# A change to a kernel

A Trainium2 kernel in raw Bass. Each change is traced through the code before it is run; then its result is given, and at the end why.

## The inputs

From the reference program:

~~~python
D_MODEL = 1024
BATCH = 1
SEQ = 1024
DEPTH = 2
DEC_BATCH = 1
DEC_SEQ = 1024
PAST_LEN = 128
N_MIXERS = 2
HEAD_DIM = 64
N_HEADS_A = 16
DILATIONS = ((128, 1), (512, 4), (2048, 16))
N_DIL = len(DILATIONS)
DIL_BLOCK_Q = 64
N_BUCKETS = 32
T5_MAX_DISTANCE = 1024
N_HEADS_B = 16
GRID_W = 64
NA_KH = 8
NA_KW = 16
NA_COL_BLOCK = 16
NA_KEY_COLS = NA_COL_BLOCK + NA_KW
N_GROUPS = 4
EXPERTS_PER_GROUP = 8
N_EXPERTS = N_GROUPS * EXPERTS_PER_GROUP
TOP_K = 2
D_EXPERT = 512
ALPHA = (2 * DEPTH) ** 0.25
BETA = (8 * DEPTH) ** -0.25
N_A_LAYERS = (DEPTH + 1) // 2
N_B_LAYERS = DEPTH // 2
LN_EPS = 1e-5
NEG_INF = -1e30
kernel_name = "hybrid_dilated_neighbourhood_hmoe_encoder"
_drawn_inputs = setup_inputs
def setup_inputs(seed: int = 0) -> dict:
    key = jax.random.key(seed)
    ks = jax.random.split(key, 17)
    f32 = jnp.float32
    def nrm(k, shape, scale):
        return jax.random.normal(k, shape, f32) * scale
    da = N_HEADS_A * HEAD_DIM
    db = N_HEADS_B * HEAD_DIM
    return {
        "x_prompt": nrm(ks[0], (BATCH, SEQ, D_MODEL), 1.0),
        "x_sample": nrm(ks[1], (DEC_BATCH, DEC_SEQ, D_MODEL), 1.0),
        "t5_table": nrm(ks[2], (N_BUCKETS, N_HEADS_A), 0.5),
        "w_qkv_a": nrm(ks[3], (N_A_LAYERS, D_MODEL, N_DIL * 3 * da), D_MODEL ** -0.5),
        "w_o_a": nrm(ks[4], (N_A_LAYERS, da, D_MODEL), BETA * da ** -0.5),
        "w_qkv_b": nrm(ks[5], (N_B_LAYERS, D_MODEL, 3 * db), D_MODEL ** -0.5),
        "w_o_b": nrm(ks[6], (N_B_LAYERS, db, D_MODEL), BETA * db ** -0.5),
        "rpb_b": nrm(ks[7], (N_B_LAYERS, N_HEADS_B, 2 * NA_KH - 1, 2 * NA_KW - 1), 0.5),
        "ln_g": 1.0 + nrm(ks[8], (DEPTH, 2, D_MODEL), 0.02),
        "ln_b": nrm(ks[9], (DEPTH, 2, D_MODEL), 0.02),
        "w_rg": nrm(ks[10], (DEPTH, D_MODEL, N_GROUPS), D_MODEL ** -0.5),
        "b_rg": nrm(ks[11], (DEPTH, N_GROUPS), 0.01),
        "w_re": nrm(ks[12], (DEPTH, D_MODEL, N_EXPERTS), D_MODEL ** -0.5),
        "b_re": nrm(ks[13], (DEPTH, N_EXPERTS), 0.01),
        "w1": nrm(ks[14], (DEPTH, N_EXPERTS, D_MODEL, D_EXPERT), D_MODEL ** -0.5),
        "w3": nrm(ks[15], (DEPTH, N_EXPERTS, D_MODEL, D_EXPERT), D_MODEL ** -0.5),
        "w2": nrm(ks[16], (DEPTH, N_EXPERTS, D_EXPERT, D_MODEL), BETA * D_EXPERT ** -0.5),
    }
def setup_inputs(seed=0):
    import zlib
    import numpy as np
    out = dict(_drawn_inputs(seed))
    spreads = {}
    factors = {'t5_table': 2.685, 'b_rg': 7.175, 'b_re': 6.652}
    for name, (base, spread) in spreads.items():
        noise = np.random.default_rng([zlib.crc32(name.encode()), seed]).standard_normal(out[name].shape)
        drawn = base * np.exp(spread * noise) if base else spread * noise
        out[name] = __import__('jax').numpy.asarray(drawn.astype(out[name].dtype))
    for name, factor in factors.items():
        out[name] = (out[name] * factor).astype(out[name].dtype)
    return out
~~~

## The kernel

This version passes the check below. Parts that the changes do not touch are left out, as marked.

~~~python
from contextlib import ExitStack, contextmanager
import math
import numpy as np
import concourse.bass as bass
from concourse import mybir
F32 = mybir.dt.float32
F32R = mybir.dt.float32r
BF16 = mybir.dt.bfloat16
I32 = mybir.dt.int32
U32 = mybir.dt.uint32
ALU = mybir.AluOpType
ACT = mybir.ActivationFunctionType
AX = mybir.AxisListType
P = 128
D = 1024
KC = D // P
# ... lines 17 to 21 left out
HALF = 512
HEADS = 16
HD = 64
# ... lines 25 to 50 left out
W13_PIECES = 8
# ... lines 52 to 131 left out
    def sem(name):
        taken.append(nc.alloc_semaphore(f"{tag}_{name}"))
        return taken[-1]
# ... lines 135 to 139 left out
def project_qkv(nc, tag, x, w, ident, classes, qT, kT, v, clear=(), bias=None, late=None):
    with ExitStack() as ctx:
        def sb(name, shape, dt=F32):
            return ctx.enter_context(nc.sbuf_tensor(f"{tag}_{name}", shape, dt))
        sem = ctx.enter_context(phase_semaphores(nc, tag))
        n_g = len(classes)
        PASSES = SEQ // HALF
        KH = KC // 2
        COLS = HALF // 2
        PRODUCTS = 7
# ... lines 150 to 162 left out
        x_hi = sb("x_hi", [P, PRODUCTS, KH, HALF], F32R)
        x_lo = sb("x_lo", [P, PRODUCTS, KH, HALF], F32R)
# ... lines 165 to 171 left out
        ps_x = ctx.enter_context(nc.psum_tensor(f"{tag}_ps_x", [P, 2, KH, P], F32))
# ... lines 173 to 276 left out
        with nc.Block() as block:
            @block.gpsimd
            def _(pool):
# ... lines 280 to 333 left out
                def norm_late_rows():
                    pool.memset(late_power[:], -0.5).then_inc(late_ready, 1)
                    pool.wait_ge(x_turned, TILES_OF_PASS)
# ... lines 337 to 355 left out
                if bias:
                    diagonal_bias()
                    pool.wait_ge(x_turned, TILES_OF_PASS)
# ... lines 359 to 363 left out
                if clear:
                    zeros = x_rows[:, 0, 0, 0:2 * P]
                    pool.wait_ge(x_turned, ALL_TILES)
# ... lines 367 to 375 left out
            def _(sp):
                def load_x(c):
# ... lines 378 to 382 left out
                    if x_before(c) is not None:
                        sp.wait_ge(x_turned, x_before(c) + 1)
# ... lines 385 to 400 left out
                def store_result(n, m, u):
# ... lines 402 to 414 left out
                    def store_parts(part, joined, done):
                        part = part[:, u, :].rearrange("c (r i) -> c r i", r=r)
                        if joined:
                            sp.dma_start(rows[HD:3 * HD], part).then_inc(done, 16)
                        else:
                            sp.dma_start(rows[0:HD], part[0:HD]).then_inc(done, 16)
                            sp.dma_start(rows[3 * HD:4 * HD], part[HD:P]).then_inc(done, 16)
# ... lines 422 to 454 left out
            def _(pe):
                def turn(c):
# ... lines 457 to 463 left out
                    for k in range(KH):
                        done = pe.transpose(ps_x[:, c % 2, k, :], x_place(c)[:, 0, bass.ts(k, P)], ident[:])
                    done.then_inc(x_turned, 1)
                def product(p):
# ... lines 468 to 473 left out
                    for u in range(2):
# ... lines 475 to 482 left out
                        for piece in range(1 if kind < 2 else 2):
                            out = bank if kind < 2 else bank[:, bass.ts(piece, COLS)]
                            for k in range(KH):
                                if kind < 2:
                                    own, all_ = bass.ts(u, P), slice(0, HALF)
                                    parts = ((w_hi[:, slot, k, own], x_hi[:, m, k, all_]),
                                             (w_hi[:, slot, k, own], x_lo[:, m, k, all_]),
                                             (w_lo[:, slot, k, own], x_hi[:, m, k, all_]))
                                else:
                                    toks = bass.ts(2 * u + piece, P)
                                    parts = ((x_hi[:, m, k, toks], w_hi[:, slot, k, :]),
                                             (x_hi[:, m, k, toks], w_lo[:, slot, k, :]),
                                             (x_lo[:, m, k, toks], w_hi[:, slot, k, :]))
# ... lines 496 to 520 left out
            def scale_of(kind):
                return HD ** -0.5 if kind == 0 else 1.0
            @block.scalar
            def _(act):
                def w_high(p):
# ... lines 526 to 536 left out
                    act.activation(w_hi[:, p % W_RING], src, ACT.Copy).then_inc(w_hi_done, 1)
                def x_high(c):
# ... lines 539 to 541 left out
                    act.wait_ge(x_turned, c + 1)
                    act.activation(x_hi[:, m, :, bass.ts(t, P)], ps_x[:, c % 2], ACT.Copy).then_inc(x_hi_done, 1)
                def begin(p, u):
# ... lines 545 to 553 left out
                    for row, col in (((0, 0), (1, 1)), ((1, 0),), ((0, 1),))[m]:
                        act.activation(result(row, col, u), ps_out[:, (2 * p + u) % BANKS, :], ACT.Copy
                                       ).then_inc(begun, 1)
                def late_sum(i):
# ... lines 558 to 562 left out
                    act.activation(late_unused, late_rows[i % LATE_RING], ACT.Copy, accum_out=late_total[:, i % 2]
# ... lines 564 to 571 left out
                def finish(p):
# ... lines 573 to 577 left out
                    for u in range(2):
# ... lines 579 to 588 left out
                        act.activation(in_class_order(r, stage[:, u, :].bitcast(F32R), True),
                                       in_class_order(r, result(seq, side, u), False), ACT.Copy, scale=scale_of(kind)
# ... lines 591 to 616 left out
            def _(dve):
                def w_sum(p):
# ... lines 619 to 627 left out
                    dve.tensor_tensor(w_whole[:], w_raw[:, raw_of(n, first_block)],
                                      w_raw[:, raw_of(n, second)], ALU.add if sign > 0 else ALU.subtract
                                      ).then_inc(w_summed, 1)
                def w_low(p):
# ... lines 632 to 635 left out
                    dve.tensor_tensor(w_lo[:, p % W_RING], whole, w_hi[:, p % W_RING].bitcast(F32), ALU.subtract
                                      ).then_inc(w_lo_done, 1)
                def x_low(c):
                    h, m, t = x_tile(c)
                    dve.wait_ge(x_hi_done, c + 1)
                    dve.tensor_tensor(x_lo[:, m, :, bass.ts(t, P)], ps_x[:, c % 2],
                                      x_hi[:, m, :, bass.ts(t, P)].bitcast(F32), ALU.subtract).then_inc(x_lo_done, 1)
                def add(out, a, b, op):
                    dve.tensor_tensor(out, a, b, op).then_inc(added, 1)
                def gather_parts(p, u):
# ... lines 646 to 650 left out
                    if m in (1, 2):
# ... lines 652 to 655 left out
                        add(result(1, 1, u), result(1, 1, u), result(row, col, u),
                            (ALU.subtract, ALU.add)[m - 1])
                        return
                    dve.wait_ge(out_done, 2 * p + u + 1)
                    if m in (4, 5):
                        if m == 5:
                            dve.wait_ge(added, adds_before(p - 1) + 2 * u + 1)
                        add(result(0, 0, u), result(0, 0, u), bank, (ALU.add, ALU.subtract)[m - 4])
# ... lines 664 to 677 left out
                    dve.sem_inc(completed, 1)
                def low_parts(p):
# ... lines 680 to 685 left out
                    for u in range(2):
# ... lines 687 to 690 left out
                        dve.scalar_tensor_tensor(
                            out=in_class_order(r, stage_lo[:, u, :].bitcast(F32R), True),
                            in0=in_class_order(r, result(row, col, u), False), scalar=scale_of(kind),
                            in1=in_class_order(r, stage[:, u, :], True), op0=ALU.mult, op1=ALU.subtract
# ... lines 695 to 788 left out
V_COLS = 2 * HD + 2
LOW = 2 * (HD + 1)
B_COLS = 3 * KEYS + 2 * KEYS + P
W_PARTS = 4
WK = KC // W_PARTS
def diagonal_tiles():
    every = slice(0, P)
    masked = REL - REACH - HD
    out = [(every, slice(0, REACH), 0, masked), (every, slice(REACH, KEYS), 0, REL),
           (every, slice(KEYS, 2 * KEYS), 0, REL - REACH),
           (every, slice(2 * KEYS, 3 * KEYS - REACH), 0, REL - REACH),
           (every, slice(3 * KEYS - REACH, 3 * KEYS), 0, masked)]
    for u in range(2):
        out.append((every, slice((3 + u) * KEYS, (4 + u) * KEYS), 1, REL - P * u))
    out.append((every, slice(5 * KEYS, 5 * KEYS + P), 2, REL))
# ... lines 804 to 811 left out
class MergeInputs:
    ROWS_OF_TILE = 2 * 25 * V_COLS // 2
    def __init__(self, ctx, nc, tag, n_g, w_o, split):
        self.sem = ctx.enter_context(phase_semaphores(nc, tag))
# ... lines 816 to 818 left out
        if split:
            self.wo_hi = ctx.enter_context(nc.sbuf_tensor(f"{tag}_wo_hi", [P, KC, D], F32R))
            self.wo_lo = ctx.enter_context(nc.sbuf_tensor(f"{tag}_wo_lo", [P, KC, D], F32R))
# ... lines 822 to 825 left out
    def part(self, i):
        return slice(WK * i, WK * i + WK)
# ... lines 828 to 841 left out
def dilated_attention(nc, ident, scratch, merge):
# ... lines 843 to 852 left out
    for t in range(SEQ_TILES):
        r, half = t % 4, t // 4
        jobs.append(dict(g=1, t=t, nk=KEYS, bias=(3 + half) * KEYS, chunk=V0[1] + 2 * r,
                         q=slice(half * HALF + r * P, half * HALF + r * P + P), k=lambda x, r=r: of_class(x, 4, r)))
# ... lines 857 to 861 left out
    with ExitStack() as ctx:
        def sb(name, shape, dt=F32):
            return ctx.enter_context(nc.sbuf_tensor(f"da_{name}", shape, dt))
        sem = ctx.enter_context(phase_semaphores(nc, "da"))
# ... lines 866 to 886 left out
        turned = sem("turned")
# ... lines 888 to 895 left out
        with nc.Block() as block:
# ... lines 897 to 901 left out
            def top_rows(g, head):
                to, of = (slice(HD * high_place(kind, head), HD * high_place(kind, head) + HD) for kind in (1, 0))
                return q_top[to, g, head, :].bitcast(F32R), q_cross[of, g, head, :]
            def v_loads(u):
                hp, s = units[u]
                own, to = bass.ts(hp, P), slice(1, 1 + P)
                v0 = scratch.v[s * N_DIL, :, own].rearrange("(c u p) n -> u p c n", u=2, p=HD)
                out = [(v_two[HD:P, s, 0:SEQ_TILES, to], v0[0]), (v_two[0:HD, s, 1:SEQ_TILES + 1, to], v0[1])]
# ... lines 910 to 963 left out
            def _(pool):
                for i, (pad, value) in enumerate((
                        (k_parts[:, 0, :, 0:REACH], 0.0), (k_parts[:, 0, :, REACH + SEQ:K_PAD], 0.0),
                        (v_two[0:HD, :, 0, :], 0.0), (v_two[HD:P, :, SEQ_TILES, :], 0.0),
# ... lines 968 to 983 left out
            def _(pe):
# ... lines 985 to 1001 left out
                def transposes(j):
# ... lines 1003 to 1007 left out
                    for head in range(2):
                        for c in range(nc_):
                            done = pe.transpose(ps_t[:, j % 2, head * nc_ + c, :],
                                                prob[:, j % 2, head, bass.ts(c, P)], ident[:])
                    done.then_inc(turned, 1)
                def outputs(j):
# ... lines 1014 to 1020 left out
                    for head in range(2):
                        own = slice((HD + 1) * head, (HD + 1) * head + HD + 1)
                        for c in range(nc_):
                            for side in range(2):
                                rows_of = bass.ts(side, HD)
                                done = pe.matmul(ps_o[rows_of, j % 2, own], probT[:, j % 4, head * nc_ + c, rows_of],
                                                 v_two[:, u % 2, job["chunk"] + c, own], start=(c == 0),
                                                 stop=(c == nc_ - 1), tile_position=(0, HD * side))
# ... lines 1029 to 1042 left out
            def _(dve):
                dve.memset(q_top[HD:P, :, 0, :], 0.0).then_inc(q_zeroed, 1)
                dve.memset(q_top[0:HD, :, 1, :], 0.0).then_inc(q_zeroed, 1)
                def add_bias(j):
# ... lines 1047 to 1055 left out
                    dve.sem_inc(stepped, 1)
# ... lines 1057 to 1073 left out
            def _(act):
# ... lines 1075 to 1078 left out
                def exps(j):
                    u, n, job = work[j]
                    for head in range(2):
                        act.wait_ge(biased, 2 * j + head + 1)
                        if head == 0 and j >= 2:
                            act.wait_ge(turned, j - 1)
# ... lines 1085 to 1087 left out
                def copy(j):
                    u, n, job = work[j]
                    act.wait_ge(turned, j + 1)
# ... lines 1091 to 1093 left out
                    act.activation(probT[:, j % 4, 0:m, :], ps_t[:, j % 2, 0:m, :], ACT.Copy
# ... lines 1095 to 1109 left out
def merge_and_norm(nc, tag, inputs, x, gain, shift, w_rg, b_rg, w_re, b_re, ident, logits, scratch):
# ... lines 1111 to 1117 left out
    with ExitStack() as ctx:
        def sb(name, shape, dt=F32):
            return ctx.enter_context(nc.sbuf_tensor(f"{tag}_{name}", shape, dt))
        def ps(name, shape):
            return ctx.enter_context(nc.psum_tensor(f"{tag}_{name}", shape, F32))
        sem = inputs.sem
        if inputs.split:
            wo_hi, wo_lo = inputs.wo_hi, inputs.wo_lo
        else:
            wo_hi = sb("wo_hi", [P, KC, D], F32R)
            wo_lo = sb("wo_lo", [P, KC, D], F32R)
        wr = sb("wr", [P, KC, P])
# ... lines 1130 to 1139 left out
        oT_hi = sb("oT_hi", [P, 2, KC, P], F32R)
        oT_lo = sb("oT_lo", [P, 2, KC, P], F32R)
# ... lines 1142 to 1149 left out
        x1T = sb("x1T", [P, KC, P])
        ps_o = ps("ps_o", [P, 2, 4, P])
        ps_x = ps("ps_x", [P, 2, 4, P])
        ps_h = ps("ps_h", [P, H_BANKS, HALF])
        ps_l = ps("ps_l", [P, P])
# ... lines 1155 to 1174 left out
        def spread(w):
            return by_pair(w).unsqueeze(3).to_broadcast([P, PAIRS, 2, HD])
        with nc.Block() as block:
# ... lines 1178 to 1205 left out
            def _(pe):
                def turn_o(t):
                    pe.wait_ge(merges, t + 1)
                    for h in range(2):
                        if t:
                            pe.wait_ge(o_lo, 2 * (t - 1) + h + 1)
                        for k in range(4):
                            done = pe.transpose(ps_o[:, h, k, :], merged[:, t % 2, bass.ts(4 * h + k, P)], ident[:])
                        done.then_inc(o_turned, 1)
                def project(t, h):
# ... lines 1216 to 1219 left out
                    for k in range(KC):
# ... lines 1221 to 1228 left out
                        for m, (stationary, moving) in enumerate(parts):
                            done = pe.matmul(ps_h[:, bank, :], stationary, moving, start=(k == 0 and m == 0),
                                             stop=(k == KC - 1 and m == 2))
                    done.then_inc(projected, 1)
                def turn_x(t):
                    pe.wait_ge(x1_done, t + 1)
                    for h in range(2):
                        if t:
                            pe.wait_ge(x1T_done, 2 * (t - 1) + h + 1)
                        for k in range(4):
                            done = pe.transpose(ps_x[:, h, k, :], x1[:, t % 2, bass.ts(4 * h + k, P)], ident[:])
                        done.then_inc(x1_turned, 1)
                def route(t):
# ... lines 1242 to 1246 left out
                    for k in range(KC):
                        done = pe.matmul(ps_l[:], x1T[:, k, :], wr[:, k, :], start=(k == 0), stop=(k == KC - 1))
# ... lines 1249 to 1263 left out
            def _(act):
# ... lines 1265 to 1268 left out
                def scale(t):
                    if n_g > 1 and t >= ACT_FROM:
                        act.wait_ge(weighted, t + 1)
                        for g in (0, 2):
                            for head in range(HEADS):
                                rows = heads(t % 2, g)[:, head // 2, head % 2, :]
                                done = act.activation(rows, rows, ACT.Copy, scale=weight[:, g, head:head + 1])
                        done.then_inc(scaled, 1)
                def hi(t):
                    for h in range(2):
# ... lines 1279 to 1281 left out
                        act.activation(oT_hi[:, t % 2, 4 * h:4 * h + 4, :], ps_o[:, h], ACT.Copy).then_inc(o_hi, 1)
                def copy_x(t):
                    for h in range(2):
# ... lines 1285 to 1287 left out
                        act.activation(x1T[:, 4 * h:4 * h + 4, :], ps_x[:, h], ACT.Copy).then_inc(x1T_done, 1)
# ... lines 1289 to 1292 left out
                def split_high(i):
                    if not inputs.split:
                        ks = inputs.part(i)
                        act.wait_ge(w_loaded[i], 16)
                        act.activation(wo_hi[:, ks, :], w_raw[:, ks, :], ACT.Copy).then_inc(wo_hi_done, 1)
# ... lines 1298 to 1324 left out
            def _(pool):
                pool.memset(power[:], -0.5).then_inc(ready, 1)
                pool.memset(wr[:], 0.0).then_inc(padded, 1)
                for n, i in enumerate(BY_POOL if not inputs.split else ()):
                    ks = inputs.part(i)
                    pool.wait_ge(wo_hi_done, n + 1)
                    pool.tensor_tensor(wo_lo[:, ks, :], w_raw[:, ks, :], wo_hi[:, ks, :].bitcast(F32), ALU.subtract
# ... lines 1332 to 1337 left out
            def _(dve):
# ... lines 1339 to 1343 left out
                def weigh_first(t):
# ... lines 1345 to 1357 left out
                    dve.tensor_tensor(by_branch(gap[:]), by_pair(low[:]).unsqueeze(1).to_broadcast([P, n_g, PAIRS, 2]),
                                      stat(u, 0), ALU.subtract).then_inc(gapped, 1)
# ... lines 1360 to 1388 left out
                def lo(t):
                    for h in range(2):
                        dve.wait_ge(o_hi, 2 * t + h + 1)
                        at = (slice(None), t % 2, slice(4 * h, 4 * h + 4))
                        dve.tensor_tensor(oT_lo[at], ps_o[:, h], oT_hi[at].bitcast(F32), ALU.subtract
# ... lines 1394 to 1403 left out
                def measure(t):
# ... lines 1405 to 1409 left out
                    dve.sem_inc(stepped, 1)
# ... lines 1411 to 1414 left out
                def centre(t):
# ... lines 1416 to 1423 left out
                    dve.scalar_tensor_tensor(out=centred[:], in0=res[:], scalar=mean_var[:, u, 0:1], in1=gain_sb[:],
                                             op0=ALU.subtract, op1=ALU.mult).then_inc(gained, 1)
# ... lines 1426 to 1443 left out
                def split_low(i):
                    if not inputs.split:
                        ks = inputs.part(i)
                        dve.wait_ge(wo_hi_done, len(BY_POOL) + i + 1)
                        dve.tensor_tensor(wo_lo[:, ks, :], w_raw[:, ks, :], wo_hi[:, ks, :].bitcast(F32), ALU.subtract
# ... lines 1449 to 1479 left out
class Routing:
    def __init__(self, ctx, nc, tag):
        def sb(name, shape, dt=F32):
            return ctx.enter_context(nc.sbuf_tensor(f"{tag}_{name}", shape, dt))
# ... lines 1484 to 1488 left out
class ExpertWeights:
    def __init__(self, ctx, nc, tag, w1, w3, w2):
        sem = ctx.enter_context(phase_semaphores(nc, f"{tag}_raw"))
        self.w1, self.w3, self.w2 = w1, w3, w2
        self.w13_raw = ctx.enter_context(nc.sbuf_tensor(f"{tag}_w13_raw", [P, 2 * W13_PIECES, D], F32))
        self.w2_raw = ctx.enter_context(nc.sbuf_tensor(f"{tag}_w2_raw", [P, W2_PIECES, D], F32))
        self.w_hi = ctx.enter_context(nc.sbuf_tensor(f"{tag}_w_hi", [P, W13_PIECES, D], F32R))
        self.w13_loaded = [sem(f"w13_loaded{i}") for i in range(W13_PIECES // 2)]
        self.w2_loaded = [sem(f"w2_loaded{i}") for i in range(W2_PIECES // 2)]
    def load_w13(self, eng, e, side, i):
        w = (self.w1, self.w3)[i // 2][bass.ds(e, 1), (i % 2) * HALF:(i % 2 + 1) * HALF, :]
        at = side * W13_PIECES + 2 * i
# ... lines 1501 to 1503 left out
    def split_first(self, act, pieces):
        for p in pieces:
            if p % 2 == 0:
                act.wait_ge(self.w13_loaded[p // 2], 32)
            act.activation(self.w_hi[:, p, :], self.w13_raw[:, p, :], ACT.Copy)
# ... lines 1509 to 1511 left out
def route_tokens(nc, tag, routing, weights, const, scratch):
    with ExitStack() as ctx:
        def sb(name, shape, dt=F32):
            return ctx.enter_context(nc.sbuf_tensor(f"{tag}_{name}", shape, dt))
        sem = ctx.enter_context(phase_semaphores(nc, tag))
# ... lines 1517 to 1546 left out
        change, used, new, count, fetch, ahead, after, pack = (sb(n, [1, B]) for n in (
            "change", "used", "new", "count", "fetch", "ahead", "after", "pack"))
# ... lines 1549 to 1573 left out
        with nc.Block() as block:
            @block.sync
            def _(sp):
                loaded = weights.w13_loaded
                for i in range(len(loaded)):
                    sp.sem_inc(loaded[i], 16)
# ... lines 1580 to 1584 left out
            def _(pe):
# ... lines 1586 to 1592 left out
                for i in range(2):
                    done = pe.matmul(ps_expert[:, i], passed_by[:, i:i + 1], const.ident[:, 0:B], start=True, stop=True)
# ... lines 1595 to 1611 left out
            def _(act):
# ... lines 1613 to 1616 left out
                weights.split_first(act, range(W13_PIECES - 2))
                act.wait_ge(expert_turned, 1)
                act.activation(expert_side[:], ps_expert[:], ACT.Copy).then_inc(expert_copied, 1)
                weights.split_first(act, range(W13_PIECES - 2, W13_PIECES))
                act.wait_ge(blocks_marked, 1)
                for t in range(T):
                    act.activation(token_at[:, t], at_block[:, t], ACT.Copy, scale=token[:, t:t + 1]
                                   ).then_inc(tokens_marked, 1)
            @block.gpsimd
            def _(pool):
# ... lines 1627 to 1638 left out
                link(pool.tensor_tensor(change[:, 1:B], expert_side[:, 0, 1:B], expert_side[:, 0, 0:B - 1], ALU.subtract))
# ... lines 1640 to 1657 left out
                pool.wait_ge(weights.w13_loaded[W13_PIECES // 2 - 1], 32)
# ... lines 1659 to 1661 left out
            def _(dve):
# ... lines 1663 to 1678 left out
                dve.tensor_tensor(g_shift[:], g_log, wide(o["g_max"], G), ALU.subtract).then_inc(shifted, 1)
# ... lines 1680 to 1688 left out
                dve.tensor_tensor(o["gap"], o["max2"], o["max1"], ALU.subtract).then_inc(shifted, 1)
# ... lines 1690 to 1703 left out
                tt(starts[:], ends[:], n_rows[:], ALU.subtract)
# ... lines 1705 to 1730 left out
                link(dve.tensor_scalar(o["both"], o["gap_exp"], 1.0, None, ALU.add))
# ... lines 1732 to 1735 left out
                tt(gates_lo[:], gates[:], gates_hi[:].bitcast(F32), ALU.subtract)
# ... lines 1737 to 1757 left out
def closing_programs(sem, space, gain, shift, out, scratch, tiles):
# ... lines 1759 to 1807 left out
    def close_gpsimd(pool):
        pool.sem_inc(rested, 1)
# ... lines 1810 to 1825 left out
    def close_scalar(act):
        def add_up(t):
# ... lines 1828 to 1832 left out
            act.activation(unused[:, 0], rows[:, t % RING], ACT.Copy, accum_out=total[:, t % 2]).then_inc(summed, 1)
# ... lines 1834 to 1885 left out
def experts(nc, tag, routing, weights, ident, scratch, gain, shift, out, tiles):
    with ExitStack() as ctx:
        def sb(name, shape, dt=F32):
            return ctx.enter_context(nc.sbuf_tensor(f"{tag}_{name}", shape, dt))
        def ps(name, shape):
            return ctx.enter_context(nc.psum_tensor(f"{tag}_{name}", shape, F32))
        sem = ctx.enter_context(phase_semaphores(nc, tag))
        FC = D_EXPERT // P
        CHUNK = 11
        W13_LOADS = W13_PIECES // 2
        DVE_LOWS = 6
        POOL_LOWS = W13_PIECES - DVE_LOWS
        W2_LOADS = W2_PIECES // 2
        w13_raw, w2_raw = weights.w13_raw, weights.w2_raw
        w_hi = weights.w_hi
        w2_high = sb("w2_high", [P, W2_PIECES, D], F32R)
        w_lo = sb("w_lo", [P, EXPERT_PIECES, D], F32R)
        x_row = sb("x_row", [P, D])
        column = sb("column", [P, 1], U32)
        y_column = sb("y_column", [P, 1], U32)
        share = sb("share", [P, 1])
        sb("x_shift", [P, 104])
        xT_hi = sb("xT_hi", [P, KC, P], F32R)
        xT_lo = sb("xT_lo", [P, KC, P], F32R)
        gate = sb("gate", [P, D_EXPERT])
# ... lines 1911 to 1921 stand in the diff
        x_loaded = sem("x_loaded")
        x_turned = sem("x_turned")
        x_hi = sem("x_hi")
        x_lo = sem("x_lo")
        w13_hi = sem("w13_hi")
        dve_lo = sem("dve_lo")
        pool_lo = sem("pool_lo")
        pool_first = sem("pool_first")
        w13_used = sem("w13_used")
        w2_hi = sem("w2_hi")
        w2_lo = sem("w2_lo")
        w2_used = sem("w2_used")
        gated = sem("gated")
        hidden_done = sem("hidden_done")
        h_turned = sem("h_turned")
        h_hi = sem("h_hi")
        h_lo = sem("h_lo")
# ... lines 1939 to 1967 left out
        with nc.Block() as block:
# ... lines 1969 to 1983 left out
                over_blocks(sp, body)
                for i in range(W13_LOADS):
                    sp.wait_ge(w13_loaded[i], 16 * N_EXPERTS + 16)
                close_sync(sp)
            @block.tensor
            def _(pe):
                pe.sem_inc(x_turned, 2)
                pe.sem_inc(w13_used, W13_PIECES)
                pe.sem_inc(w2_used, W2_PIECES)
                pe.sem_inc(h_turned, 1)
                def turn_x(b):
                    pe.wait_ge(x_loaded, 16 * b + 16)
                    for h in range(2):
# ... lines 1997 to 2003 stand in the diff
                    m_hi, m_lo = moving
                    pe.matmul(out, hi, m_hi, start=k_first, stop=False)
                    pe.matmul(out, hi, m_lo, start=False, stop=False)
                    return pe.matmul(out, lo, m_hi, start=False, stop=k_last)
                def up(b, n):
                    pe.wait_ge(x_lo, 2 * b + 2)
                    pe.wait_ge(hidden_done, b + 1)
                    for p in range(W13_PIECES):
                        low, each, first_piece = low_of(p)
                        pe.wait_ge(low, each * (n + 1) + p - first_piece + 1)
                        out = (ps_gate, ps_up)[p // 4]
                        for j in range(2):
                            k = 2 * (p % 4) + j
                            cols = bass.ts(j, D_EXPERT)
                            done = products(out[:], (xT_hi[:, k, :], xT_lo[:, k, :]),
                                            (w_hi[:, p, cols], w_lo[:, p, cols]), k == 0, k == KC - 1)
                        done.then_inc(w13_used, 1)
                def down(b, n):
                    pe.wait_ge(h_lo, b + 1)
                    pe.wait_ge(y_done, 2 * b + 2)
                    for k in range(FC):
                        pe.wait_ge(w2_lo, W2_PIECES * (n + 1) + k + 1)
                        p = W13_PIECES + k
# ... lines 2027 to 2031 left out
                def turn_h(b):
# ... lines 2033 to 2035 left out
                    for k in range(FC):
                        done = pe.transpose(ps_h[:, k, :], gate[:, bass.ts(k, P)], ident[:])
# ... lines 2038 to 2048 left out
                pe.sem_inc(freed, 1)
                last = used_blocks(pe) - 1
                down(last, Block(pe, last).count)
            def split_w13(eng, b, n, side, pieces, part):
                for p in pieces:
                    at = side * W13_PIECES + p
                    raw = w13_raw[:, p, :] if first(b) else w13_raw[:, bass.ds(at, 1), :].rearrange("p a n -> p (a n)")
                    if part == "hi":
                        if p % 2 == 0:
                            eng.wait_ge(w13_loaded[p // 2], 16 * n + 16)
                        eng.wait_ge(w13_used, W13_PIECES * b + p + 1)
                        eng.activation(w_hi[:, p, :], raw, ACT.Copy).then_inc(w13_hi, 1)
                    else:
                        eng.wait_ge(w13_hi, W13_PIECES * n + p + 1)
                        eng.tensor_tensor(w_lo[:, p, :], raw, w_hi[:, p, :].bitcast(F32), ALU.subtract
                                          ).then_inc(low_of(p)[0], 1)
            @block.scalar
            def _(act):
                act.sem_inc(w13_hi, 2 * W13_PIECES)
                act.sem_inc(w2_hi, W2_PIECES)
                def split_next(b, at, pieces):
                    with act.If(at.next_new > 0):
                        split_w13(act, b + 1, at.count + at.next_new, at.next_side, pieces, "hi")
                def silu(b):
                    act.wait_ge(w13_used, W13_PIECES * b + W13_PIECES + 4)
                    act.wait_ge(h_turned, b + 1)
                    act.activation(gate[:], ps_gate[:], ACT.Silu).then_inc(gated, 1)
                def x_parts(b):
# ... lines 2077 to 2083 stand in the diff
                            act.wait_ge(w2_loaded[k // 2], 16 * n)
                        act.wait_ge(w2_used, W2_PIECES * b + k + 1)
                        act.activation(w2_high[:, k, :], w2_raw[:, k, :], ACT.Copy).then_inc(w2_hi, 1)
                def h_parts(b):
                    act.wait_ge(h_turned, b + 2)
                    act.wait_ge(w2_used, W2_PIECES * b + W2_PIECES)
                    act.activation(hT_hi[:], ps_h[:], ACT.Copy).then_inc(h_hi, 1)
                def block_of(b, at):
                    split_next(b, at, range(4))
                    silu(b)
                    split_next(b, at, range(4, 8))
                    x_parts(b + 1)
                    with act.If(at.new > 0):
# ... lines 2097 to 2101 left out
                    h_parts(b - 1)
                    block_of(b, at)
                over_blocks(act, body)
                h_parts(used_blocks(act) - 1)
                close_scalar(act)
            @block.vector
            def _(dve):
                dve.sem_inc(y_done, 2)
                dve.sem_inc(dve_lo, 2 * DVE_LOWS)
                dve.sem_inc(w2_lo, 2 * W2_PIECES)
                dve.sem_inc(hidden_done, 1)
                def multiply(b):
                    dve.wait_ge(gated, b + 1)
                    dve.wait_ge(w13_used, W13_PIECES * b + 2 * W13_PIECES)
                    dve.tensor_tensor(gate[:], gate[:], ps_up[:], ALU.mult).then_inc(hidden_done, 1)
# ... lines 2117 to 2125 stand in the diff
                    dve.wait_ge(shared, b + 1)
                    dve.wait_ge(y_stored, 16 * b + 16)
                    dve.wait_ge(w2_used, W2_PIECES * b + 2 * W2_PIECES)
                    for h in range(2):
                        dve.tensor_scalar(y[:, bass.ts(h, HALF)], ps_y[:, h, :], share[:], None, ALU.mult
                                          ).then_inc(y_done, 1)
                def h_parts(b):
                    dve.wait_ge(h_hi, b + 1)
                    dve.tensor_tensor(hT_lo[:], ps_h[:], hT_hi[:].bitcast(F32), ALU.subtract).then_inc(h_lo, 1)
                def split_w2(b, n):
                    for k in range(W2_PIECES):
                        p = W13_PIECES + k
                        dve.wait_ge(w2_hi, W2_PIECES * n + k + 1)
                        dve.tensor_tensor(w_lo[:, p, :], w2_raw[:, k, :], w2_high[:, k, :].bitcast(F32), ALU.subtract
# ... lines 2140 to 2153 left out
                for p in range(DVE_LOWS, W13_PIECES):
                    dve.tensor_tensor(w_lo[:, p, :], w13_raw[:, p, :], w_hi[:, p, :].bitcast(F32), ALU.subtract
# ... lines 2156 to 2166 left out
            def _(pool):
                pool.sem_inc(pool_lo, 2 * POOL_LOWS)
                def gather_x(b):
                    if first(b):
                        pool.indirect_dma_start(out=x_row[:], out_offset=None, in_=scratch.x1,
                                                in_offset=bass.IndirectOffsetOnAxis(ap=routing.tokens[:, 0:1], axis=0)
                                                ).then_inc(x_loaded, 16)
                        pool.sem_inc(picked, 1)
                        return
                    pool.wait_ge(x_turned, 2 * b + 2)
# ... lines 2177 to 2179 left out
                    pool.sem_inc(stepped, 1)
                    pool.indirect_dma_start(out=x_row[:], out_offset=None, in_=scratch.x1,
# ... lines 2182 to 2188 left out
                def add_y_two_before(b):
# ... lines 2190 to 2192 left out
                    pool.sem_inc(stepped, 1)
# ... lines 2194 to 2196 left out
                def rest(b, at):
                    with pool.If(at.next_new > 0):
                        split_w13(pool, b + 1, at.count + at.next_new, at.next_side, range(DVE_LOWS, W13_PIECES), "lo")
# ... lines 2200 to 2205 left out
                pool.sem_inc(y_picked, 1)
# ... lines 2207 to 2212 left out
                for i in range(POOL_LOWS):
                    pool.wait_ge(pool_first, i + 1)
                    pool.sem_inc(pool_lo, 1)
# ... lines 2216 to 2223 left out
                pool.sem_inc(stepped, 1)
# ... lines 2225 to 2227 left out
def grid_attention(nc, ident, scratch, merge):
# ... lines 2229 to 2241 left out
    with ExitStack() as ctx:
        def sb(name, shape, dt=F32):
            return ctx.enter_context(nc.sbuf_tensor(f"ga_{name}", shape, dt))
        sem = ctx.enter_context(phase_semaphores(nc, "ga"))
# ... lines 2246 to 2265 left out
        turned = sem("turned")
# ... lines 2267 to 2273 left out
        with nc.Block() as block:
            def qk_loads(u):
# ... lines 2276 to 2278 left out
                for head in range(2):
                    keep = slice(HD * high_place(1, head), HD * high_place(1, head) + HD)
# ... lines 2281 to 2310 left out
            def _(pool):
# ... lines 2312 to 2314 left out
                for i in range(W_PARTS):
                    ks = merge.part(i)
                    pool.wait_ge(merge.w_loaded[i], 16)
                    pool.tensor_copy(merge.wo_hi[:, ks, :], merge.raw(i)).then_inc(merge.hi_done, 1)
                    pool.wait_ge(merge.hi_done, i + 1)
                    pool.tensor_tensor(merge.wo_lo[:, ks, :], merge.raw(i), merge.wo_hi[:, ks, :].bitcast(F32),
                                       ALU.subtract).then_inc(merge.lo_done, 1)
            @block.tensor
            def _(pe):
# ... lines 2324 to 2339 left out
                def transposes(j):
# ... lines 2341 to 2344 left out
                    for part, chunks in enumerate((range(3), range(3, n))):
                        if j >= 1:
                            pe.wait_ge(turned_sb, 2 * (j - 1) + part + 1)
                        for c in chunks:
                            done = pe.transpose(ps_t[:, part, c - chunks[0], :], prob[:, j % 2, bass.ts(c, P)],
                                                ident[:])
                        done.then_inc(turned, 1)
                def outputs(j):
# ... lines 2353 to 2358 left out
                    own = slice((HD + 1) * head, (HD + 1) * head + HD + 1)
                    for c in range(n):
                        for side in range(2):
                            rows_of = bass.ts(side, HD)
                            done = pe.matmul(ps_o[rows_of, j % 2, own], probT[:, j % 2, c, rows_of],
                                             v_two[:, u % 2, c0 + c, own], start=(c == 0), stop=(c == n - 1),
                                             tile_position=(0, HD * side))
# ... lines 2366 to 2376 left out
            def _(dve):
                dve.memset(q_top[HD:P, :, 0, :], 0.0).then_inc(q_zeroed, 1)
                dve.memset(q_top[0:HD, :, 1, :], 0.0).then_inc(q_zeroed, 1)
                def add_bias(j):
# ... lines 2381 to 2390 left out
                    dve.sem_inc(stepped, 1)
# ... lines 2392 to 2397 left out
                def place(j):
                    u, i, head, c0, n, col, keys_of = work[j]
                    dve.wait_ge(summed, j + 1)
                    own = slice((HD + 1) * head, (HD + 1) * head + HD + 1)
# ... lines 2402 to 2409 left out
            def _(act):
# ... lines 2411 to 2415 left out
                def exps(j):
                    u, i, head, c0, n, col, keys_of = work[j]
                    act.wait_ge(biased, j + 1)
                    if j >= 2:
                        act.wait_ge(turned, 2 * (j - 2) + 2)
                    act.activation(prob[:, j % 2, 0:keys_of], minus_s[:, j % 3, 0:keys_of], ACT.Exp,
                                   bias=rows[:, u % 2, i, LOW + head:LOW + head + 1], scale=-1.0).then_inc(exped, 1)
                def copy(j):
# ... lines 2424 to 2426 left out
                    for part, chunks in enumerate((range(3), range(3, n))):
                        act.wait_ge(turned, 2 * j + part + 1)
                        act.activation(probT[:, j % 2, chunks[0]:chunks[-1] + 1, :],
                                       ps_t[:, part, 0:len(chunks), :], ACT.Copy).then_inc(turned_sb, 1)
# ... lines 2431 to 2440 left out
class Constants:
    def __init__(self, ctx, nc, ident):
        def sb(name, shape, dt=F32):
            return ctx.enter_context(nc.sbuf_tensor(f"const_{name}", shape, dt))
        self.ident = ident
# ... lines 2446 to 2453 left out
def load_constants(nc, const, c_ident, c_iota, c_token, c_less, c_first_row, c_turns):
    loaded, filled = nc.alloc_semaphore("const_loaded"), nc.alloc_semaphore("const_filled")
    with nc.Block() as block:
        @block.sync
        def _(sp):
            sp.dma_start(const.raw[:], c_less).then_inc(loaded, 16)
            sp.dma_start(const.ident[:], c_ident).then_inc(loaded, 16)
# ... lines 2461 to 2466 left out
        def _(act):
            act.wait_ge(loaded, 96)
            act.activation(const.less[:], const.raw[:], ACT.Copy)
            act.activation(const.ones[:], const.ident[:], ACT.Copy, scale=0.0, bias=1.0)
# ... lines 2471 to 2473 left out
def build(nc, a, y):
    scratch = Scratch(nc)
    with nc.sbuf_tensor("ident", [P, P], F32) as ident, ExitStack() as kept:
        const = Constants(kept, nc, ident)
        load_constants(nc, const, a["c_ident"], a["c_iota"], a["c_token"], a["c_less"], a["c_first_row"],
                       a["c_turns"])
        def attend_and_finish(tag, layer, n_g, attention, x, w_o, out, tiles=range(TILES)):
            with ExitStack() as ctx:
                routing = Routing(ctx, nc, tag)
                with ExitStack() as held:
                    inputs = MergeInputs(held, nc, f"{tag}_in", n_g, w_o, n_g == 1)
                    attention(nc, ident, scratch, inputs)
                    merge_and_norm(nc, f"{tag}_mn", inputs, x, a["ln_g"][layer, 0], a["ln_b"][layer, 0],
                                   a["w_rg"][layer], a["b_rg"][layer], a["w_re"][layer], a["b_re"][layer],
                                   ident, routing.logits, scratch)
                with ExitStack() as held:
                    weights = ExpertWeights(held, nc, f"{tag}_ex", a["w1"][layer], a["w3"][layer], a["w2"][layer])
                    route_tokens(nc, f"{tag}_rt", routing, weights, const, scratch)
                    experts(nc, f"{tag}_ex", routing, weights, ident, scratch, a["ln_g"][layer, 1], a["ln_b"][layer, 1],
                            out, tiles)
        bias = BiasWork(scratch, a["rpb_b"][0], a["c_edge"], a["c_inner"], a["t5_table"], a["c_bucket"])
        project_qkv(nc, "qa", a["x"], a["w_qkv_a"][0], ident, TOKEN_CLASSES, scratch.qT, scratch.kT, scratch.v,
# ... lines 2496 to 2498 left out
        project_qkv(nc, "qb", scratch.x2, a["w_qkv_b"][0], ident, (1,), scratch.qT, scratch.kT, scratch.v,
# ... lines 2500 to 2517 left out
~~~

## The check

Each version is built for the chip and then run in the instruction-level simulator with its race detector on. The run must end, and the outputs must be finite and agree with the reference within bounds. A version can fail by a data race, a semaphore race, a deadlock, NaN or inf, wrong values, a read of memory that it has not written, or a refusal by the build. The simulator fills memory that was never written with NaN and refuses most reads of bytes that still belong to an earlier tile.

## Change 1, to the kernel above

~~~diff
--- before.py
+++ after.py
@@ -1911,11 +1911,13 @@
         hT_hi = sb("hT_hi", [P, FC, P], F32R)
         hT_lo = sb("hT_lo", [P, FC, P], F32R)
         y = sb("y", [P, D])
-        ps_x = ps("ps_x", [P, 2, 4, P])
+        ps_x = ps("ps_x", [P, 2, KC, HD])
         ps_gate = ps("ps_gate", [P, D_EXPERT])
         ps_up = ps("ps_up", [P, D_EXPERT])
         ps_h = ps("ps_h", [P, FC, P])
         ps_y = ps("ps_y", [P, 2, HALF])
+        def by_half(turned):
+            return turned.rearrange("p k (r n) -> p r k n", r=2)
         w13_loaded, w2_loaded = weights.w13_loaded, weights.w2_loaded
         picked = sem("picked")
         stepped = sem("stepped")
@@ -1997,7 +1999,10 @@
                         if not first(b):
                             pe.wait_ge(x_lo, 2 * b + h - 1)
                         for k in range(4):
-                            done = pe.transpose(ps_x[:, h, k, :], x_row[:, bass.ts(4 * h + k, P)], ident[:])
+                            for r in range(2):
+                                toks = bass.ts(r, HD)
+                                done = pe.transpose(ps_x[:, r, 4 * h + k, :], x_row[toks, bass.ts(4 * h + k, P)],
+                                                    ident[toks, toks], tile_position=(HD * r, 0))
                         done.then_inc(x_turned, 1)
                 def products(out, stationary, moving, k_first, k_last):
                     hi, lo = stationary
@@ -2077,7 +2082,8 @@
                     for h in range(2):
                         act.wait_ge(x_turned, 2 * b + h + 3)
                         act.wait_ge(w13_used, W13_PIECES * b + W13_PIECES)
-                        act.activation(xT_hi[:, 4 * h:4 * h + 4, :], ps_x[:, h], ACT.Copy).then_inc(x_hi, 1)
+                        ks = slice(4 * h, 4 * h + 4)
+                        act.activation(by_half(xT_hi[:, ks, :]), ps_x[:, :, ks, :], ACT.Copy).then_inc(x_hi, 1)
                 def split_w2(b, n):
                     for k in range(W2_PIECES):
                         if k % 2 == 0:
@@ -2117,9 +2123,9 @@
                 def x_parts(b):
                     for h in range(2):
                         dve.wait_ge(x_hi, 2 * b + h + 1)
-                        at = (slice(None), slice(4 * h, 4 * h + 4))
-                        dve.tensor_tensor(xT_lo[at], ps_x[:, h], xT_hi[at].bitcast(F32), ALU.subtract
-                                          ).then_inc(x_lo, 1)
+                        ks = slice(4 * h, 4 * h + 4)
+                        dve.tensor_tensor(by_half(xT_lo[:, ks, :]), ps_x[:, :, ks, :],
+                                          by_half(xT_hi[:, ks, :].bitcast(F32)), ALU.subtract).then_inc(x_lo, 1)
                 def outputs(b):
                     dve.wait_ge(y_done, 2 * b + 2)
                     dve.tensor_copy(share[:], routing.shares[:, bass.ds(b, 1)]).then_inc(shared, 1)
~~~

### Trace

1. The hunks, in order.
- Hunk 1: `ps_x` goes from `[P, 2, 4, P]` to `[P, 2, KC, HD]`, and a helper `by_half` views `p k (r n)` as `p r k n` with r=2.
- Hunk 2: `turn_x` splits each transpose into two by token half `r`. It writes `ps_x[:, r, 4 * h + k, :]` from `x_row[toks, ...]` with `ident[toks, toks]` and `tile_position=(HD * r, 0)`. The semaphores `x_turned` and `x_lo` keep their counts.
- Hunk 3: the ScalarE copy reads `ps_x[:, :, ks, :]` into `by_half(xT_hi[:, ks, :])`; waits are unchanged.
- Hunk 4: the VectorE subtract reads `ps_x[:, :, ks, :]` and `by_half(xT_hi...)`, and writes `by_half(xT_lo...)`; waits are unchanged.

2. Space and bank map. Before: 2 × 4 × 128 fp32 = 1024 values = 4096 bytes a partition. After: 2 × 8 × 64 = 1024 values, again 4096 bytes, so the PSUM total stays as it was. The second index strides 512 fp32 = 2048 bytes, one bank. Call the two banks of `ps_x` X0 and X1.
- Before: the second index was `h`, so half h=0 lived in X0 alone and half h=1 in X1 alone.
- After: the second index is `r`. Chunk `4 * h + k` sits at bytes 256·(4h+k) within each bank. Half h=0 holds bytes 0 to 1023 of both X0 and X1; half h=1 holds bytes 1024 to 2047 of both.
Both halves now share both banks, on all 128 partitions.

3. Shapes and legality of the transposes. The input `x_row[toks, bass.ts(4 * h + k, P)]` is 64 partitions × 128 columns, starting at partition 0 for r=0 and 64 for r=1. `ident[toks, toks]` is the 64 × 64 diagonal block on the same partitions, itself an identity. The output is 128 partitions × 64 fp32, starting at partition 0. The Trainium skill, "TensorE: Matmul & The Clock Gate", says the tile row must match the operands' start partition and the tile column the output's start partition: (0, 0) and (64, 0) match. The output is fp32, 256 bytes inside one bank. Whether the builder's `transpose` takes `tile_position` is not shown; the printed uses of it elsewhere are on `matmul`.

4. Do two row tiles write one bank? Row tile 0 (r=0) writes only `ps_x[:, 0]`, which is X0, and row tile 64 (r=1) writes only `ps_x[:, 1]`, which is X1. The loop alternates X0, X1 for k = 0 to 3. The index `r` in `ps_x[:, r, 4 * h + k, :]` keeps the row tiles in separate banks. Nothing accumulates in `ps_x`, so the cleared written-bits do no harm. `done` is the transpose with k=3, r=1, and matmuls finish in program order, so `x_turned` covers all eight.

5. Values. `ps_x[p, r, c, n]` holds `x_row[64r + n, 128c + p]`. The source `ps_x[:, :, ks, :]` has shape [128, 2, 4, 64]. `by_half(xT_hi[:, ks, :])` has the same shape, element (r, k, n) being `xT_hi[p, 4h + k, 64r + n]`. So token 64r+n lands in column 64r+n of chunk 4h+k, as before. `xT_lo` uses the same view on output and second input, and the subtract has one PSUM input. Every byte read for half h is written by the eight transposes of half h. The data mapping is right.

6. Same-byte ordering. `x_turned` starts at 2 by `pe.sem_inc(x_turned, 2)`. For b=0 the transposes of h=0 raise it to 3 and those of h=1 to 4. ScalarE waits `x_turned >= 2 * b + h + 3`: 3 and 4 for b=0; 5 and 6 for b=1; 13 and 14 for b=5. VectorE waits `x_hi >= 2 * b + h + 1`, so it follows the copy of the same half. TensorE, for b ≥ 1, waits `x_lo >= 2 * b + h - 1`: b=1 gives 1 for h=0 and 2 for h=1, the subtracts of block 0 for the same half. Each byte's write, two reads and rewrite remain chained.

7. Do different engines now meet in one bank? The Trainium skill, "PSUM — Partial Sum Buffer", states that any two different engines on one bank and quadrant at once collide, at disjoint columns too and for two reads too, and that guarding must go by bank, not by address. The old waits guarded by `h`, which was the bank. Three pairs follow.
- TensorE h=1 against ScalarE h=0, block 0. With `first(b)` true, TensorE has no wait between h=0 and h=1. After `done.then_inc(x_turned, 1)` for h=0 the count is 3. ScalarE's other wait is `w13_used >= W13_PIECES * b + W13_PIECES` = 8, met by `pe.sem_inc(w13_used, W13_PIECES)`. ScalarE may then read bytes 0 to 1023 of X0 and X1 while TensorE writes bytes 1024 to 2047 of the same banks. No printed wait orders them either way.
- ScalarE h=1 against VectorE h=0, any block. VectorE h=0 starts at `x_hi >= 2b + 1`. ScalarE h=1 waits only on `x_turned` and `w13_used`; it never waits on `x_lo` of this block. Both are released by the end of the h=0 copy, and both read X0 and X1.
- TensorE h=0 of block b against VectorE h=1 of block b−1. For b=1 the wait is `x_lo >= 1`, while the h=1 subtract is the one that makes 2.

8. Can other lines close these pairs? The TensorE loop over blocks (lines 2038 to 2048) and the call sites of the first `x_parts` are left out. For the third pair, `up(b - 1)` waits `x_lo >= 2b`, which would close it if it comes ahead of `turn_x(b)` on TensorE; that order is unseen, so this pair stays open only as a possibility. The first two pairs lie inside the printed `for h in range(2)` bodies: consecutive trips of `turn_x` and of both `x_parts` carry only the quoted waits. For a later block such as b=5, TensorE h=1 waits `x_lo >= 10`, a count of block 4, which says nothing about ScalarE's h=0 read of block 5. Outside lines cannot insert an order between those trips.

9. Remaining places. No increment or wait is added or removed, so the semaphore arithmetic is that of the old version and gives no new deadlock or semaphore race. `up` still waits `x_lo >= 2 * b + 2` before reading `xT_hi` and `xT_lo`, which covers both halves. ScalarE's rewrite of `xT_hi` still follows `w13_used`.

10. Weighing. Space, shapes, tile positions and values hold. A refusal of `tile_position` on a transpose, or of the 4-D operands, would come first at build time, but no printed line points to it. The fault shown by the code is the loss of bank separation: the TensorE writes of h=1 and the ScalarE read of h=0 are unordered in X0 and X1 from block 0 of the first `experts` call, and the ScalarE and VectorE reads follow as a second pair. The missing order holds on every schedule. The remaining doubt is whether the detector tracks whole banks at disjoint columns. The forecast is a PSUM bank conflict, reported as a data race.

Verdict before the run: it fails with a data race (chance of passing: 14 in 100).

### Result

The version failed with a data race.

~~~text
PsumBankConflict: PSUM bank conflict (core 0): Activation READ(a_ex_ps_x) and the earlier PE WRITE(a_ex_ps_x) both use PSUM bank 0, partitions 0-31, and nothing orders them: the earlier instruction is PE instruction #14902 and engine Activation is only synchronized with PE instructions through #14895.
Prior Instruction I-35476 :  PE Matmult out=[dt.float32@a_ex_ps_x_set+448:[[1024, 128], [1, 64]]] in=[dt.float32@ident_set:[[128, 64], [1, 64]], dt.float32@a_ex_x_row_set+896:[[1024, 64], [1, 128]]] start_tensor_calc=True stop_tensor_calc=True is_transpose=True tile_size=(64, 128) tile_position=(0, 0) 
Current Instruction I-36498 : ACT Activation wait:S[a_ex_w13_used]>=8 out=[dt.float32r@a_ex_xT_hi_set:[[1024, 128], [64, 2], [128, 4], [1, 64]]] in=[dt.float32@a_ex_ps_x_set:[[1024, 128], [512, 2], [1, 256]], 0, 1, 0] func=ActivationFunctionType.Copy  update:S[a_ex_x_hi]++1
~~~

## Trying a fix

Step 7's first pair: PE #14902 writes chunk 7 (`+448`), while Activation, past `w13_used` at 8, is synchronized only through #14895, the end of h=0. Three waits must guard both banks: both halves turned before copies, both copied before subtracts, both subtracted before transposes.

~~~diff
--- before.py
+++ after.py
@@ -1998,5 +1998,5 @@
                     for h in range(2):
                         if not first(b):
-                            pe.wait_ge(x_lo, 2 * b + h - 1)
+                            pe.wait_ge(x_lo, 2 * b)
                         for k in range(4):
                             for r in range(2):
@@ -2081,5 +2081,5 @@
                 def x_parts(b):
                     for h in range(2):
-                        act.wait_ge(x_turned, 2 * b + h + 3)
+                        act.wait_ge(x_turned, 2 * b + 4)
                         act.wait_ge(w13_used, W13_PIECES * b + W13_PIECES)
                         ks = slice(4 * h, 4 * h + 4)
@@ -2123,5 +2123,5 @@
                 def x_parts(b):
                     for h in range(2):
-                        dve.wait_ge(x_hi, 2 * b + h + 1)
+                        dve.wait_ge(x_hi, 2 * b + 2)
                         ks = slice(4 * h, 4 * h + 4)
                         dve.tensor_tensor(by_half(xT_lo[:, ks, :]), ps_x[:, :, ks, :],
~~~

Each stage now starts after the previous engine has finished both halves, so no two engines share X0 or X1. The three counts are those the h=1 trips already awaited, and nothing between the trips feeds an earlier stage, so no deadlock follows. Increments and space stay unchanged. The risk is a fault hidden behind this stop, in the row-tiled transposes or in left-out block code. A pass is likely. Chance of passing: 86 in 100.

The patched version passed the check.

The run confirms the three waits together in the simulator; the version was not run on a chip. They cure the fault and keep the row tiles. The cause's "Three waits must guard both banks" is too strong for TensorE's: step 8 leaves the third pair open on unprinted lines, and no run tested that edit alone. Given up is the overlap of one half's stage with the other half's next stage. No other printed place needs mending.

## Why change 1 failed

The rule comes from the Trainium skill, "PSUM — Partial Sum Buffer": two engines must be ordered per bank and quadrant, even at disjoint columns. The earlier kernel had the same wait, `x_turned >= 2 * b + h + 3`, and was safe because `h` was the bank.

A chip would be harmed wherever the accesses overlap in time: that page gives a collision error and wrong data for the reader (not run).

The trace in hindsight. Step 7 decided it: its first pair is the reported one, and it rests on the bank map of step 2. Both steps hold.

The result settles two doubts: the build accepted `tile_position` on a transpose (steps 3 and 10), and the detector tracks banks at disjoint columns (step 10). The pass of the patched version supports the mapping of step 5 in the simulator only.

Step 7 took `first(b)` as true for block 0 without its definition. Step 8 left the third pair open on unprinted loop lines. Its sentence "Outside lines cannot insert an order between those trips" is too strong, because an order need not stand between the trips. For b ≥ 1, ScalarE's wait for `w13_used` at `W13_PIECES * b + W13_PIECES` follows `up(b - 1)`. If TensorE runs `turn_x(b)` before `up(b - 1)`, that wait also orders both halves' transposes before the copies. Its argument for block 5 therefore rests on the left-out loop order. The reported fault is in block 0, where the count of 8 comes from `pe.sem_inc(w13_used, W13_PIECES)`. The second and third pairs failing on their own: not run.

To carry over. When a change alters which index of a PSUM tensor selects the bank, map every writer and reader to banks again. Check that waits counted per half still order each pair of engines per bank and quadrant, reads against reads included.
